# A change to a kernel

A Trainium2 kernel in raw Bass. Each change is traced through the code before it is run; then its result is given, and at the end why.

## The inputs

From the reference program:

~~~python
D_MODEL = 1024
BATCH = 1
SEQ = 256
DEPTH = 2
GDN_HEADS = 4
GDN_HEAD_DIM = 128
GDN_WIDTH = GDN_HEADS * GDN_HEAD_DIM
GDN_CONV = 4
GDN_CHUNK = 64
RWKV_HEADS = 8
RWKV_HEAD_DIM = 64
RWKV_WIDTH = RWKV_HEADS * RWKV_HEAD_DIM
RWKV_W_LORA = 64
RWKV_A_LORA = 64
RWKV_G_LORA = 128
RWKV_IN = 3 * RWKV_WIDTH + RWKV_W_LORA + RWKV_A_LORA + RWKV_G_LORA
SB_HEADS = 8
SB_HEAD_DIM = 64
SB_WIDTH = SB_HEADS * SB_HEAD_DIM
SB_BLOCK = 128
N_BRANCH = 3
IN_SPLITS = (3 * GDN_WIDTH, GDN_WIDTH, GDN_HEADS, GDN_HEADS, RWKV_IN, 3 * SB_WIDTH, N_BRANCH * D_MODEL)
D_IN = 3 * GDN_WIDTH + GDN_WIDTH + 2 * GDN_HEADS + RWKV_IN + 3 * SB_WIDTH + N_BRANCH * D_MODEL
D_FF_DENSE = 2816
N_EXPERTS = 8
TOP_K = 2
D_FF_EXPERT = 3584
N_DENSE_LAYERS = (DEPTH + 1) // 2
N_MOE_LAYERS = DEPTH // 2
RMS_EPS = 1e-6
GN_EPS = 64e-5
L2_EPS = 1e-6
kernel_name = "hybrid_gdn_rwkv7_stickbreak_moe"
~~~

The reference program's inputs, by name, type and shape:

~~~text
x: float32 [1, 256, 1024]
norm_mix_g: float32 [2, 1024]
w_in: float32 [2, 1024, 8456]
gdn_conv_w: float32 [2, 4, 1536]
gdn_a_log: float32 [2, 4]
gdn_dt_bias: float32 [2, 4]
gdn_norm_g: float32 [2, 128]
rwkv_mu: float32 [2, 1792]
rwkv_w0: float32 [2, 512]
rwkv_w2: float32 [2, 64, 512]
rwkv_a0: float32 [2, 512]
rwkv_a2: float32 [2, 64, 512]
rwkv_g2: float32 [2, 128, 512]
rwkv_k_k: float32 [2, 512]
rwkv_k_a: float32 [2, 512]
rwkv_r_k: float32 [2, 8, 64]
rwkv_ln_g: float32 [2, 512]
rwkv_ln_b: float32 [2, 512]
w_branch_gdn: float32 [2, 512, 1024]
w_branch_rwkv: float32 [2, 512, 1024]
w_branch_sb: float32 [2, 512, 1024]
w_out: float32 [2, 1024, 1024]
norm_ffn_g: float32 [2, 1024]
ffn_w_gate: float32 [1, 1024, 2816]
ffn_w_up: float32 [1, 1024, 2816]
ffn_w_down: float32 [1, 2816, 1024]
router_w: float32 [1, 1024, 8]
moe_w_gate: float32 [1, 8, 1024, 3584]
moe_w_up: float32 [1, 8, 1024, 3584]
moe_w_down: float32 [1, 8, 3584, 1024]
final_norm_g: float32 [1024]
~~~

## The kernel

This version passes the check below. Parts that the changes do not touch are left out, as marked.

~~~python
import math
from contextlib import ExitStack
import concourse.bass as bass
from concourse import mybir
F32 = mybir.dt.float32
I32 = mybir.dt.int32
ALU = mybir.AluOpType
ACT = mybir.ActivationFunctionType
AX_X = mybir.AxisListType.X
P = 128
D = 1024
KD = D // P
T = 256
NT = T // P
# ... lines 15 to 22 left out
FFD, FFE, NE = 2816, 3584, 8
# ... lines 24 to 27 left out
CAP = 80
MAX_PASSES = 2 * T // CAP + NE
MIN_PASSES = -(-2 * T // CAP)
# ... lines 31 to 47 left out
    def by(self, ins, n=1):
# ... lines 49 to 54 left out
def build(nc, a, out):
    ctx = ExitStack()
    with ctx:
# ... lines 58 to 66 left out
        x = sb("x", [P, NT, D])
        hn = sb("hn", [P, NT, D])
        hnT = sb("hnT", [P, KD, T])
        oT = sb("oT", [P, 3, GH, T])
        ident = sb("ident", [P, P])
# ... lines 72 to 75 left out
        before = sb("before", [P, P])
# ... lines 77 to 85 left out
        slots_iota = sb("slots_iota", [P, CAP])
# ... lines 87 to 95 left out
        stat = sb("stat", [P, 64])
# ... lines 97 to 110 left out
        def down_slot(n):
            lo = 2 * KH * HSLOT
            return pool[:, lo + 2 * n * D:lo + min(2 * n + (3 if n == 2 else 2), FB) * D].rearrange("p (f n) -> p f n", n=D)
        assert 2 * KH * HSLOT + FB * D <= MRING * SLOT
        banks = [ctx.enter_context(nc.psum_tensor(f"bank{i}", [P, 512], F32)) for i in range(8)]
        proj, B = banks[:2], banks[2:]
# ... lines 117 to 155 left out
        Av = region(512).rearrange("p (t j n) -> p t j n", t=NT, j=2)
        RU = region(512).rearrange("p (t j n) -> p t j n", t=NT, j=2)
        RC = region(512).rearrange("p (t j n) -> p t j n", t=NT, j=2)
        WcT = region(512).rearrange("p (b t j n) -> p b t j n", b=2, t=NT, j=2)
        Z = region(NCH * 256).rearrange("p (c j n) -> p c j n", c=NCH, j=2)
        Ec = region(16).rearrange("p (t j n) -> p t j n", t=NT, j=2)
        Dc = region(8).rearrange("p (j n) -> p j n", j=2)
        sv = region(1024).rearrange("p (t n) -> p t n", t=NT)
        sv_end = top[0]
        assert sv_end + 1024 <= hl_at
        KR = hn[:, 0, :].rearrange("p (t j k n) -> p t j k n", t=NT, j=2, k=2)
        BK = hn[:, 1, :].rearrange("p (t j k n) -> p t j k n", t=NT, j=2, k=2)
        y_tok = oT[:, 2].rearrange("p h t -> p (h t)").rearrange("p (t n) -> p t n", t=NT)
        top[0] = shared
        absz = region(1536).rearrange("p (b n) -> p b n", b=4)
        sp = region(1536).rearrange("p (b n) -> p b n", b=4)
        att = region(1536).rearrange("p (b n) -> p b n", b=4)
        top[0] = max(top[0], 2 * KH * HSLOT + FB * D)
        open_gate = region(OPEN * 2 * T).rearrange("p (m s t) -> p m s t", m=OPEN, s=2)
        mT_at = top[0]
        mT = region(KD * T).rearrange("p (j t) -> p j t", j=KD)
        gate = region(1024).rearrange("p (b n) -> p b n", b=2)
        mtmp = region(1024, sv_end).rearrange("p (b n) -> p b n", b=2)
        top[0] = MRING * SLOT
# ... lines 180 to 185 stand in the diff
        sel = region(NT * CAP).rearrange("p (t n) -> p t n", t=NT)
        selw = region(NT * CAP).rearrange("p (t n) -> p t n", t=NT)
        selwT = region(T)
        ye = hnT[:, 0:4, :].rearrange("p k t -> p (k t)")
        fgain = hnT[:, 4:8, :].rearrange("p k t -> p (k t)")
        rt = region(NT * 16 * NE).rearrange("p (t k e) -> p t k e", t=NT, k=16)
        rs = region(64)
        table = region(32)
        selb = region(NT * CAP).rearrange("p (t n) -> p t n", t=NT)
        pass_expert = sb("pass_expert", [1, 32], I32)
        upto = region(NE * NE).rearrange("p (e f) -> p e f", e=NE)
        steps_of = region(max(NE * NE, 16 * NE))
        vec_loaded = [sem(f"vec{l}_loaded") for l in range(DEPTH)]
        par_loaded = sem("par_loaded")
        x_loaded = [sem(f"x{t}_loaded") for t in range(NT)]
        fgain_loaded = sem("fgain_loaded")
        ident_ready = sem("ident_ready")
        consts_ready = sem("consts_ready")
        pool_step = sem("pool_step")
        vec_mm = sem("vec_mm")
        vec_ready = sem("vec_ready")
        slot_loaded = [sem(f"slot{i}_loaded") for i in range(MRING)]
        hid_loaded, dwn_loaded = slot_loaded[0:2 * KH], slot_loaded[2 * KH:2 * KH + 3]
        hid_used = sem("hidden_used")
        dwn_used = sem("down_used")
        out_stored = sem("out_stored")
# ... lines 212 to 226 left out
        for l in range(DEPTH):
# ... lines 228 to 245 left out
            if l == 0:
# ... lines 247 to 249 left out
                for f in range(0, FFD, SW):
                    it["ffn"].append((
                        add_load(tiled(a["ffn_w_gate"][0])[:, :, f:f + SW], (KD, SW), FFN_SLOTS),
                        add_load(tiled(a["ffn_w_up"][0])[:, :, f:f + SW], (KD, SW), FFN_SLOTS),
                        add_load(tiled(a["ffn_w_down"][0][f:f + SW, :]), (SW // P, D), FFN_SLOTS)))
# ... lines 255 to 360 left out
        xo_mm = sig("xo_mm", 4)
        xo_ready = sig("xo_ready", 4)
        ff_mm = sig("ff_mm", 22)
        ff_silu = sig("ff_silu", 22)
        ff_ready = sig("ff_ready", 22)
        down_mm = sig("down_mm", 12)
        fx_ready = sig("fx_ready", 2)
        once = [ff_mm, ff_silu, ff_ready, down_mm, fx_ready]
        logit_mm = sem("logit_mm")
        oneh_ready = sem("oneh_ready")
        rank_mm = sem("rank_mm")
        passes_ready = sem("passes_ready")
        sel_ready = sem("sel_ready")
        gather_mm = sem("gather_mm")
        xg_ready = sem("xg_ready")
        selT_mm = sem("selT_mm")
        selT_ready = sem("selT_ready")
        he_silu, he_ready, hid_mm, dwn_mm = ff_silu.handle, ff_ready.handle, proj_mm.handle, down_mm.handle
        ye_ready = sem("ye_ready")
        sc_mm = sem("sc_mm")
        sc_added = sem("sc_added")
        fin_ready = sem("fin_ready")
        frms_ready = sem("frms_ready")
        margin_ready = sem("margin_ready")
# ... lines 385 to 390 stand in the diff
            return ap.rearrange("p (m h n) -> p m h n", h=2, n=1 << b)[:, :, h, :]
        def rep(ap, n):
            return ap.unsqueeze(1).to_broadcast([ap.shape[0], n, ap.shape[1]])
        gate_at = lambda m: 21 + m if m < OPEN else 21 + 2 * m
        branch_at = lambda m: 21 + OPEN + m if m < OPEN else 22 + 2 * m
        norm_bank = lambda t, q: (B[4], B[5], B[0], B[1])[2 * t + q]
        freed = {}
        hid_base = DEPTH * proj_mm.per_layer
        ff_base = ff_ready.per_layer
        down_base = down_mm.per_layer
        block = ctx.enter_context(nc.Block())
        @block.gpsimd
        def _(gp):
            steps = [0]
            def link(ins):
                steps[0] += 1
                ins.then_inc(pool_step, 1)
                gp.wait_ge(pool_step, steps[0])
            def keep(dst, src, pattern, base, mult, op, fill=0.0):
                link(gp.affine_select(out=dst, in_=src, pattern=pattern, compare_op=op, fill=fill, base=base,
                                      channel_multiplier=mult))
            for i, v in enumerate((RMS_EPS, L2_EPS, GN_EPS)):
                link(gp.memset(eps_c[:, i:i + 1], v))
            link(gp.memset(ones[:], 1.0))
            gp.affine_select(out=ident[:], in_=ones[:], pattern=[[-1, P]], compare_op=ALU.is_equal, fill=0.0, base=0,
# ... lines 416 to 428 left out
            folded(eye[:], ident)
# ... lines 430 to 459 left out
            link(gp.iota(slots_iota[:], pattern=[[1, CAP]], base=0, channel_multiplier=0,
# ... lines 461 to 498 left out
        def _(pe):
# ... lines 500 to 585 left out
            def transposes_of_hn(l, half, t):
                xnorm_ready.wait(pe, l, 2 * half + t + 1)
                for q in range(2):
                    for k in range(4):
                        ins = pe.transpose(norm_bank(t, q)[:, k * P:(k + 1) * P],
                                           hn[:, t, (4 * q + k) * P:(4 * q + k + 1) * P], ident[:])
# ... lines 592 to 628 left out
            def deltanet(l, steps):
# ... lines 630 to 650 left out
                g = stat[:, 0:8]
# ... lines 652 to 659 left out
                for kind in range(2):
                    for t in range(NT):
                        for h in range(GH):
                            ins = pe.transpose(B[4 * kind + t][:, h * P:(h + 1) * P],
                                               qkv[:, 4 + 4 * kind + h, t * P:(t + 1) * P], ident[:])
# ... lines 665 to 738 left out
                for t in range(NT):
                    on_ready.wait(pe, l, t + 1)
                    for h in range(GH):
                        ins = pe.transpose(B[2 + t][:, h * P:(h + 1) * P], on[:, t, h, :], ident[:])
                    onT_mm.by(ins)
            def rwkv(l, projections, steps, gates):
# ... lines 745 to 770 left out
                for q in range(2):
# ... lines 772 to 781 left out
                    for t in range(NT):
                        for k in range(2):
# ... lines 784 to 789 left out
                            for s in range(2):
                                for j in range(2):
                                    ins = pe.transpose(bank[:, (2 * s + j) * P:(2 * s + j + 1) * P], srcs[s](j), ident[:])
# ... lines 793 to 882 left out
                for t in range(NT):
                    for j in range(RP):
                        ins = pe.transpose(B[1 + t][:, j * P:(j + 1) * P], y_tok[:, t, j * P:(j + 1) * P], ident[:])
# ... lines 886 to 1021 left out
            def routing():
# ... lines 1023 to 1029 left out
                    if t == 0:
                        xo_ready.wait(pe, 1, 2)
                        transposes_of_hn(1, 1, 1)
                ins.then_inc(logit_mm, 1)
                pe.wait_ge(oneh_ready, 1)
                oh = [rt[:, t, 0, :] for t in range(NT)]
                mm(B[5][:, 0:NE], before[:], oh[0], start=True, stop=True)
                mm(B[5][:, NE:2 * NE], before[:], oh[1], start=True, stop=False)
                mm(B[5][:, NE:2 * NE], ones[:], oh[0], start=False, stop=True)
                mm(B[5][:, 2 * NE:3 * NE], ones[:], oh[0], start=True, stop=False)
                mm(B[5][:, 2 * NE:3 * NE], ones[:], oh[1], start=False, stop=True).then_inc(rank_mm, 1)
            def columns_mm(bank, cs, w, rhs, start, stop):
                for h in range(2):
                    rows = slice(64 * h, 64 * h + 64)
                    ins = mm(bank[rows, cs], w[:, rows], rhs, start=start, stop=stop, skip_group_check=True)
                return ins
            def gather(i):
                pe.wait_ge(sel_ready, i + 1)
                for k in range(KD):
                    cs = slice((k % 4) * CAP, (k % 4 + 1) * CAP)
                    for t in range(NT):
                        ins = columns_mm(B[k // 4], cs, hn[:, t, k * P:(k + 1) * P], sel[:, t, :],
                                         start=(t == 0), stop=(t == NT - 1))
                    if k % 4 == 3:
                        ins.then_inc(gather_mm, 1)
            def selection_rows(i):
                for t in range(NT):
                    ins = pe.transpose(B[0][0:CAP, t * P:(t + 1) * P], selw[:, t, :], ident[:])
                ins.then_inc(selT_mm, 1)
            def experts():
                gather(0)
                pe.wait_ge(xg_ready, 1)
                selection_rows(0)
                pe.wait_ge(passes_ready, 1)
                n_pass = pe.value_load(pass_expert[0:1, 0:1], min_val=MIN_PASSES, max_val=MAX_PASSES)
                groups = (range(0, SPLIT), range(SPLIT, FB))
                hidden_banks = ((B[2], B[3]), (proj[0], proj[1]))
                with pe.Fori(0, n_pass) as i:
                    pe.wait_ge(xg_ready, i * 2 + 2)
                    pe.wait_ge(selT_ready, i + 1)
                    for half in range(2):
                        mm(B[4 + half][0:CAP, :], zeros[:, 0:CAP], zeros[:, :], start=True, stop=False,
                           skip_group_check=True)
                    with pe.Fori(0, NR) as j:
                        def slot_tiles(n, g):
                            kk, s = n // 2, n % 2
                            for k in range(2):
                                for f in groups[g]:
                                    at = f - groups[g][0]
                                    ins = columns_mm(hidden_banks[g][s], slice(at * CAP, (at + 1) * CAP),
                                                     hidden_slot(n)[:, k, f * P:(f + 1) * P], xgT[:, 2 * kk + k, :],
                                                     start=(kk == 0 and k == 0 and at == 0),
                                                     stop=(kk == KH - 1 and k == 1))
                            return ins
                        def hidden_arrived(n):
                            pe.wait_ge(hid_loaded[n], i * (16 * NR) + j * 16 + 16 * (slot_count[n] + 1))
                        def hidden():
# ... lines 1087 to 1091 left out
                            pe.wait_ge(sc_added, i * 4 + 4)
# ... lines 1093 to 1098 left out
                            n = 2 * KH - 2
                            hidden_arrived(n)
                            slot_tiles(n, 0)
                            hidden_arrived(n + 1)
                            slot_tiles(n + 1, 0).then_inc(hid_mm, 1)
                            slot_tiles(n, 1).then_inc(hid_used, 1)
                            slot_tiles(n + 1, 1).then_inc(hid_used, 1)
                        def down(g):
                            pe.wait_ge(he_ready, i * (2 * NR) + j * 2 + (ff_base + g + 3))
                            for f in groups[g]:
                                n, at = min(f // 2, 2), f - 2 * min(f // 2, 2)
                                if at == 0:
                                    pe.wait_ge(dwn_loaded[n],
                                               i * (16 * NR) + j * 16 + 16 * (slot_count[2 * KH + n] + 1))
                            for half in range(2):
                                for f in groups[g]:
                                    n, at = min(f // 2, 2), f - 2 * min(f // 2, 2)
                                    ins = mm(B[4 + half][0:CAP, :], heT[:, f, :],
                                             down_slot(n)[:, at, half * 512:half * 512 + 512], start=False, stop=False,
                                             skip_group_check=True)
                                if g == 1:
                                    ins.then_inc(dwn_mm, 1)
                                elif half == 1:
                                    ins.then_inc(dwn_used, 1)
# ... lines 1123 to 1131 stand in the diff
                                pe.wait_ge(ye_ready, i * 2 + (max(half, t) + 1))
# ... lines 1133 to 1139 stand in the diff
                pe.transpose(proj[1][:, 0:V_ROWS], vec_rows[0:V_ROWS, l, :], ident[0:V_ROWS, 0:V_ROWS]).then_inc(vec_mm, 1)
            pe.wait_ge(ident_ready, 1)
            for l in range(DEPTH):
                first_projections(l)
                rw_steps, sb_steps, gate_steps = rwkv_projections(l), sb_projections(l), gate_projections(l)
                deltanet(l, rw_steps)
                rwkv(l, rw_steps, sb_steps, gate_steps)
                attention(l, gate_steps)
                merge(l, gate_steps)
                if l == 0:
                    dense_ffn(l)
                else:
                    routing()
                    experts()
        @block.scalar
        def _(act):
            steps = [0]
            def link(ins):
                steps[0] += 1
                ins.then_inc(act_step, 1)
                act.wait_ge(act_step, steps[0])
            A = act.activation
            def ln_exp_tables():
                act.preload_act_table_set("natural_log_exp_and_others")
            def rms(l, half):
                ln_exp_tables()
                for t in range(NT):
# ... lines 1167 to 1172 left out
                    ins = A(hn[:, t, :], x[:, t, :], ACT.Square, accum_out=stat[:, 32 + t:33 + t])
                    link(ins)
                    link(A(stat[:, 34 + t:35 + t], stat[:, 32 + t:33 + t], ACT.Ln, scale=1.0 / D, bias=eps_c[:, 0:1]))
                    rms_ready.by(A(stat[:, 36 + t:37 + t], stat[:, 34 + t:35 + t], ACT.Exp, scale=-0.5))
            def stage_steps(l, first, n, i0):
                for i in range(n):
# ... lines 1179 to 1181 left out
                    raw_ready.by(A(stage[:, (i0 + i) % 2, :, 4:260],
                                   proj_view(l, first + i), ACT.Copy))
                    yield
            def sb_steps(l):
                for i in range(4):
                    proj_mm.wait(act, l, 15 + i + 1)
                    qk_ready.by(A(qkT[:, 2 * i:2 * i + 2, :], proj_view(l, 15 + i), ACT.Copy,
                                  scale=0.125 if i < 2 else 1.0))
                    yield
                for t in range(NT):
                    proj_mm.wait(act, l, 19 + t + 1)
                    sv_ready.by(A(sv[:, t, :], proj[(l * proj_mm.per_layer + 19 + t) % 2][:, :], ACT.Copy))
# ... lines 1194 to 1199 left out
            def solver(l, run):
                for g in range(2):
                    x0_mm.wait(act, l, 2 * run + g + 1)
                    x0_ready.by(A(XX[:, g, 0], B[2 + g][:, 0:T].rearrange("p (i n) -> p i n", i=4), ACT.Copy))
                for b in range(1, 6):
                    for g in range(2):
                        n = 10 * run + 2 * (b - 1) + g
                        y_mm.wait(act, l, n + 1)
                        y_ready.by(A(Y[:, 4 * g:4 * g + 4, :], B[g][:, 0:T].rearrange("p (i n) -> p i n", i=4), ACT.Copy))
            def deltanet(l, raws):
# ... lines 1210 to 1217 left out
                square_ready.by(A(square[:, :, :], qkv[:, 0:8, :], ACT.Square))
# ... lines 1219 to 1221 left out
                A(stat[:, 60:64], head_scalars[:, l, 0, :], ACT.Exp)
                ba_abs.wait(act, l, 1)
                link(A(sc[:, 16:32], sc[:, 16:32], ACT.Exp, scale=-1.0))
# ... lines 1225 to 1243 left out
                for t in range(NT):
# ... lines 1245 to 1247 left out
                    uw_ready.by(A(U[:, t], B[t][:, :].rearrange("p (h n) -> p h n", h=GH), ACT.Copy))
                for t in range(NT):
                    uw_mm.wait(act, l, 2 + t + 1)
                    uw_ready.by(A(wT[:, t], B[2 + t][:, :].rearrange("p (t h n) -> p t h n", t=NT, h=GH), ACT.Copy,
                                  scale=-1.0))
                for t in range(NT):
                    o_mm.wait(act, l, t + 1)
                    osq_ready.by(A(on[:, t], B[t][:, :].rearrange("p (h n) -> p h n", h=GH), ACT.Square))
# ... lines 1256 to 1258 left out
                    link(A(stat[:, 44 + 4 * t:48 + 4 * t], stat[:, 44 + 4 * t:48 + 4 * t], ACT.Ln, scale=1.0 / P,
                           bias=eps_c[:, 0:1]))
                    ors_ready.by(A(stat[:, 44 + 4 * t:48 + 4 * t], stat[:, 44 + 4 * t:48 + 4 * t], ACT.Exp, scale=-0.5))
            def rwkv(l, raws, sbs):
# ... lines 1263 to 1284 left out
                krs_ready.by(A(rsq[:, :, :], rsq[:, :, :], ACT.Exp, scale=-0.5))
                all_of(raws)
                for q in range(2):
                    for t in range(NT):
                        for j in range(2):
# ... lines 1290 to 1295 left out
                            A(E[:, t, j, 2, :], bank[:, 0:P], ACT.Exp, scale=-1.0)
# ... lines 1297 to 1300 left out
                    for t in range(NT):
                        for k in range(2):
                            bank = (B[4], B[5], B[0], B[1])[2 * t + k]
                            tk_mm.wait(act, l, 4 * q + 2 * t + k + 1)
                            if k == 0:
                                A(TK[:, t, 0, :], bank[:, 0:T], ACT.Copy)
                                tk_ready.by(A(TK[:, t, 1, :], bank[:, T:2 * T], ACT.Copy, scale=-1.0))
                            else:
                                tk_ready.by(A(TK[:, t, 2:4, :], bank[:, :].rearrange("p (k n) -> p k n", k=2), ACT.Copy))
# ... lines 1310 to 1312 left out
                    av_ready.by(A(Av[:, :, :, :], B[0][:, :].rearrange("p (t j n) -> p t j n", t=NT, j=2), ACT.Copy))
                    rw_mm.wait(act, l, 2 * q + 1)
                    for b in range(2):
                        rw_ready.by(A(WcT[:, b], B[2 + b][:, 0:T].rearrange("p (t j n) -> p t j n", t=NT, j=2), ACT.Copy))
                    rw_mm.wait(act, l, 2 * q + 2)
                    rw_ready.by(A(RU[:, :, :, :], B[1][:, :].rearrange("p (t j n) -> p t j n", t=NT, j=2), ACT.Copy))
                    for t in range(NT):
                        ry_mm.wait(act, l, 2 * q + t + 1)
                        ry_ready.by(A(y_tok[:, t, q * T:(q + 1) * T], (B[5], B[0])[t][:, 0:T], ACT.Copy))
# ... lines 1322 to 1324 left out
                ysq_ready.by(A(ysq[:, :, :], y_tok[:, :, :], ACT.Square))
                yvar_ready.wait(act, l, 1)
                link(A(sc[:, 160:176], sc[:, 160:176], ACT.Ln, scale=1.0 / 64, bias=eps_c[:, 2:3]))
                yrs_ready.by(A(sc[:, 160:176], sc[:, 160:176], ACT.Exp, scale=-0.5))
            def attention(l):
                ob_ready.wait(act, l, 2)
                def log1p(h):
# ... lines 1332 to 1335 left out
                    link(A(absz[:, h % 4, :], absz[:, h % 4, :], ACT.Exp, scale=-1.0))
# ... lines 1337 to 1340 left out
                for j in range(4):
# ... lines 1342 to 1350 left out
                    oc_ready.by(A(oT[:, 2, j, :], B[4 + j % 2][:, 0:T], ACT.Copy))
# ... lines 1352 to 1366 left out
            for l in range(DEPTH):
                rms(l, 0)
                act.wait_ge(vec_ready, l + 1)
                raws, sbs = stage_steps(l, 8, 7, 6), sb_steps(l)
                deltanet(l, raws)
                rwkv(l, raws, sbs)
                attention(l)
                merge(l)
                rms(l, 1)
                if l == 0:
                    dense_ffn(l)
            act.wait_ge(margin_ready, 1)
            A(rs[:, 8:10], rs[:, 4:6], ACT.Exp).then_inc(marg_exp, 1)
            act.wait_ge(passes_ready, 1)
            n_pass = act.value_load(pass_expert[0:1, 0:1], min_val=MIN_PASSES, max_val=MAX_PASSES)
            with act.Fori(0, n_pass) as i:
                for r in range(NR):
                    act.wait_ge(hid_mm, i * NR + (hid_base + r + 1))
                    A(sge[:, 0:SPLIT, :], B[2][:, 0:SPLIT * CAP].rearrange("p (f n) -> p f n", f=SPLIT),
                      ACT.Silu).then_inc(he_silu, 1)
                    act.wait_ge(hid_used, i * (2 * KH * NR) + (2 * KH * (r + 1)))
                    A(sge[:, SPLIT:FB, :], proj[0][:, 0:(FB - SPLIT) * CAP].rearrange("p (f n) -> p f n", f=FB - SPLIT),
                      ACT.Silu).then_inc(he_silu, 1)
                for half in range(2):
# ... lines 1391 to 1402 stand in the diff
            def link(ins):
                steps[0] += 1
                ins.then_inc(dve_step, 1)
                v.wait_ge(dve_step, steps[0])
            tt, ts, stt = v.tensor_tensor, v.tensor_scalar, v.scalar_tensor_tensor
            heads = lambda bank: bank.rearrange("p (h n) -> p h n", h=4)
            def vec(l, row, n=1):
                return vecs[:, l, row:row + n]
            def scaled(l, half, t):
                rms_ready.wait(v, l, 2 * half + t + 1)
                xnorm_ready.by(ts(hn[:, t, :], x[:, t, :], stat[:, 36 + t:37 + t], None, ALU.mult))
            def turned(l, half, t):
                for q in range(2):
                    hnT_mm.wait(v, l, 4 * half + 2 * t + q + 1)
                    hnT_ready.by(tt(hnT[:, 4 * q:4 * q + 4, t * P:(t + 1) * P], heads(norm_bank(t, q)[:, :]),
                                    over(vec(l, (V_NMG, V_NFG)[half] + 4 * q, 4), P), ALU.mult))
            def lerp_steps(l):
                for at, i in enumerate(RW_ORDER):
                    raw_ready.wait(v, l, 6 + at + 1)
                    b = (6 + at) % 2
                    link(tt(hl[:, 2 * i:2 * i + 2, :], stage[:, b, :, 3:259], stage[:, b, :, 4:260], ALU.subtract))
                    for s in range(2):
                        ins = stt(hl[:, 2 * i + s, :], hl[:, 2 * i + s, :], vec(l, V_MU + 2 * i + s),
                                  stage[:, b, s, 4:260], ALU.mult, ALU.add)
# ... lines 1427 to 1451 left out
            def deltanet(l, lerps):
                link(v.memset(stage[:, :, :, 0:4], 0.0))
                for i in range(6):
                    raw_ready.wait(v, l, i + 1)
                    for tap in range(4):
                        for s in range(2):
# ... lines 1458 to 1460 left out
                            if tap == 0:
                                ins = ts(qkv[:, j, :], src, w, None, ALU.mult)
                            else:
                                ins = stt(qkv[:, j, :], src, w, qkv[:, j, :], ALU.mult, ALU.add)
# ... lines 1465 to 1474 left out
                link(ts(w[:, 1], ba[:, :, 0:4], -1.0, None, ALU.mult))
                ba_abs.by(stt(sc[:, 16:32], sc[:, 0:16], -1.0, sc[:, 0:16], ALU.mult, ALU.max))
                ba_ln.wait(v, l, 1)
                link(stt(sc[:, 32:48], sc[:, 0:16], 0.0, sc[:, 16:32], ALU.max, ALU.add))
                sp3 = sc[:, 32:48].rearrange("p (k t h) -> p k t h", k=2, t=NT)
                g_ready.by(stt(stat[:, 0:8].rearrange("p (t h) -> p t h", t=NT), sp3[:, 0], -1.0,
                               rep(stat[:, 60:64], NT), ALU.mult, ALU.mult))
# ... lines 1482 to 1487 left out
                stt(th(88), lnk, -0.5, G, ALU.mult, ALU.add)
                stt(th(80), lnq, -0.5, G, ALU.mult, ALU.add)
                stt(th(96), lnk, -0.5, G, ALU.mult, ALU.subtract)
                link(ts(th(112), sp3[:, 1], -1.0, None, ALU.mult))
                tt(th(88), th(88), th(112), ALU.add)
                ts(th(80), th(80), -0.5 * math.log(P), None, ALU.add)
                link(tt(th(104), th(96), Gt, ALU.add))
                scal_ready.by(v.memset(stat[:, 63:64], 0.0))
# ... lines 1496 to 1515 left out
                for c in range(NCH):
# ... lines 1517 to 1522 left out
                    if c < NCH - 1:
# ... lines 1524 to 1526 left out
                        for h in range(GH if c else 0):
                            ins = stt(S[:, h, :], S[:, h, :], sc[:, 64 + 4 * c + h:65 + 4 * c + h],
                                      B[5][:, h * P:(h + 1) * P], ALU.mult, ALU.add)
                        s_ready.by(ins)
                for t in range(NT):
                    osq_ready.wait(v, l, t + 1)
                    oss_ready.by(v.tensor_reduce(stat[:, 44 + 4 * t:48 + 4 * t], on[:, t], AX_X, ALU.add))
                    ors_ready.wait(v, l, t + 1)
                    on_ready.by(tt(on[:, t], heads(B[t][:, :]), over(stat[:, 44 + 4 * t:48 + 4 * t], P), ALU.mult))
                next(lerps)
                for t in range(NT):
                    onT_mm.wait(v, l, t + 1)
                    zt_ready.wait(v, l, 2)
                    oa_ready.by(stt(oT[:, 0, :, t * P:(t + 1) * P], heads(B[2 + t][:, :]), vec(l, V_GNG),
                                    zT[:, :, t * P:(t + 1) * P], ALU.mult, ALU.mult))
            def rwkv(l, lerps):
# ... lines 1543 to 1553 left out
                link(stt(rtmp2[:, :, :], aT[:, :, :], -1.0, over(vec(l, V_KA, 4), T), ALU.add, ALU.mult))
                tt(rtmp[:, :, :], r, over(vec(l, V_RK, 4), T), ALU.mult)
                link(stt(k, rtmp2[:, :, :], 1.0, k, ALU.add, ALU.mult))
# ... lines 1557 to 1613 left out
                link(ts(sc[:, 144:160], sc[:, 144:160], 1.0 / 64, None, ALU.mult))
# ... lines 1615 to 1620 left out
                for t in range(NT):
                    ynT_mm.wait(v, l, t + 1)
                    for j in range(RP):
                        ins = ts(rtmp[:, j, t * P:(t + 1) * P], B[1 + t][:, j * P:(j + 1) * P], vec(l, V_LNG + j),
# ... lines 1625 to 1631 left out
            def attention(l):
                opens = ((0,), (1,), (2,), (3,))
                for j in range(4):
                    for h in (2 * j, 2 * j + 1):
# ... lines 1636 to 1638 left out
                        sp_raw.by(stt(sp[:, h % 4, :], B[h % 4][:, 0:384], 0.0, absz[:, h % 4, :], ALU.max, ALU.add))
# ... lines 1640 to 1684 left out
            def routing():
                V = lambda k: rt[:, :, k, :]
                col = lambda k: rs[:, 2 * k:2 * k + 2]
                for t in range(NT):
                    link(ts(rt[:, t, 9, :], slots_iota[:, 0:NE], -1.0, float(NE), ALU.mult, ALU.add))
                square = [P, NE, NE]
                link(tt(upto, over(slots_iota[:, 0:NE], NE), rep(slots_iota[:, 0:NE], NE), ALU.is_ge))
                marks = -(-T // CAP)
                link(ts(table[:, 0:marks], slots_iota[:, 0:marks], float(CAP), 0.5, ALU.mult, ALU.add))
# ... lines 1694 to 1702 left out
                link(stt(V(4), V(3), NEG, V(1), ALU.mult, ALU.add))
                first_of_greatest(V(4), col(1), V(5))
                tt(col(2), col(1), col(0), ALU.subtract).then_inc(margin_ready, 1)
                tt(V(0), V(3), V(5), ALU.add).then_inc(oneh_ready, 1)
                v.wait_ge(marg_exp, 1)
                link(ts(col(5), col(4), 1.0, None, ALU.add))
# ... lines 1709 to 1715 left out
                link(ts(rt[:, 0, 6, 0:1], rt[:, 0, 6, 0:1], 1.0, None, ALU.max))
# ... lines 1717 to 1720 left out
                for t in range(NT):
                    link(stt(rt[:, t, 10, :], rt[:, 0, 8, :], float(CAP), B[5][:, NE * t:NE * t + NE], ALU.mult, ALU.add))
# ... lines 1723 to 1725 left out
            def pass_table():
                ended = steps_of[0:1, 0:MAX_PASSES * NE].rearrange("p (i e) -> p i e", i=MAX_PASSES)
                link(tt(ended, over(slots_iota[0:1, 0:MAX_PASSES], NE), rep(rt[0:1, 0, 7, :], MAX_PASSES), ALU.is_ge))
                link(v.tensor_reduce(table[0:1, 1:MAX_PASSES + 1], ended, AX_X, ALU.add))
                link(v.tensor_copy(table[0:1, 0:1], rt[0:1, 0, 7, NE - 1:NE]))
                link(ts(table[0:1, 1:MAX_PASSES + 1], table[0:1, 1:MAX_PASSES + 1], float(NE - 1), None, ALU.min))
                link(ts(table[0:1, MAX_PASSES + 1:MAX_PASSES + 2], table[0:1, 0:1], -1.0, None, ALU.add))
                v.tensor_copy(pass_expert[0:1, 0:MAX_PASSES + 2], table[0:1, 0:MAX_PASSES + 2]).then_inc(passes_ready, 1)
                v.wait_ge(passes_ready, 1)
            def places(i):
                for t in range(NT):
                    p1, p2 = rs[:, 16 + t:17 + t], rs[:, 18 + t:19 + t]
                    w1, w2 = rs[:, 12 + t:13 + t], rs[:, 14 + t:15 + t]
                    ts(sel[:, t, :], slots_iota[:], p1, None, ALU.is_equal)
                    ts(selw[:, t, :], slots_iota[:], p1, w1, ALU.is_equal, ALU.mult)
                    ts(selb[:, t, :], slots_iota[:], p2, w2, ALU.is_equal, ALU.mult).then_inc(seld, 1)
                    v.wait_ge(seld, i * 4 + (2 * t + 1))
                    stt(sel[:, t, :], slots_iota[:], p2, sel[:, t, :], ALU.is_equal, ALU.add)
                    ins = tt(selw[:, t, :], selw[:, t, :], selb[:, t, :], ALU.add)
                    if t == 0:
                        ins.then_inc(seld, 1)
                ins.then_inc(sel_ready, 1)
                v.wait_ge(sel_ready, i + 1)
                ts(rs[:, 16:20], rs[:, 16:20], -float(CAP), None, ALU.add).then_inc(seld, 1)
                v.wait_ge(seld, i * 4 + 4)
            def gathered(i):
                for q in range(2):
                    v.wait_ge(gather_mm, i * 2 + (q + 1))
                    tt(xgT[:, 4 * q:4 * q + 4, :], B[q][:, 0:4 * CAP].rearrange("p (k n) -> p k n", k=4),
                       over(vec(1, V_NFG + 4 * q, 4), CAP), ALU.mult).then_inc(xg_ready, 1)
            def selection_rows(i):
                v.wait_ge(selT_mm, i + 1)
                v.tensor_copy(selwT[0:CAP, :], B[0][0:CAP, 0:T]).then_inc(selT_ready, 1)
            def experts():
                v.memset(rs[:, 61:62], 0.0).then_inc(sc_added, 4)
# ... lines 1761 to 1770 stand in the diff
                           B[3][:, 0:SPLIT * CAP].rearrange("p (f n) -> p f n", f=SPLIT), ALU.mult).then_inc(he_ready, 1)
                        v.wait_ge(he_silu, i * (2 * NR) + (ff_base + 2 * r + 2))
                        tt(heT[:, SPLIT:FB, :], sge[:, SPLIT:FB, :],
                           proj[1][:, 0:(FB - SPLIT) * CAP].rearrange("p (f n) -> p f n", f=FB - SPLIT),
# ... lines 1775 to 1788 stand in the diff
                v.tensor_copy(vecs[:, l, 0:V_ROWS], proj[1][:, 0:V_ROWS]).then_inc(vec_ready, 1)
                v.wait_ge(vec_ready, l + 1)
                turned(l, 0, 0)
                scaled(l, 0, 1)
                turned(l, 0, 1)
                lerps = lerp_steps(l)
                deltanet(l, lerps)
                rwkv(l, lerps)
                attention(l)
                merge(l)
                if l == 0:
# ... lines 1800 to 1810 stand in the diff
                sp_.dma_start(x[:, t, :], a["x"][0, t * P:(t + 1) * P, :]).then_inc(x_loaded[t], 16)
            def vectors(l):
                for name, row, n in (("norm_mix_g", V_NMG, 8), ("norm_ffn_g", V_NFG, 8), ("rwkv_mu", V_MU, 14),
                                     ("rwkv_a0", V_A0, 4), ("rwkv_k_k", V_KK, 4), ("rwkv_k_a", V_KA, 4),
                                     ("rwkv_ln_g", V_LNG, 4), ("rwkv_ln_b", V_LNB, 4), ("gdn_norm_g", V_GNG, 1)):
                    sp_.dma_start(vec_rows[row:row + n, l, :],
                                  a[name][l].rearrange("(r n) -> r n", n=P)).then_inc(vec_loaded[l], 16)
                sp_.dma_start(vec_rows[V_RK:V_RK + 4, l, :],
                              a["rwkv_r_k"][l].rearrange("(r h) n -> r (h n)", h=2)).then_inc(vec_loaded[l], 16)
                sp_.dma_start(vec_rows[V_CONV:V_CONV + 48, l, :],
                              a["gdn_conv_w"][l].rearrange("i (r n) -> (i r) n", n=P)).then_inc(vec_loaded[l], 16)
            def load(n):
                src, _, s, _, former = loads[n]
                if former is not None:
                    sp_.wait_ge(*freed[former])
                if n == L[0]["ffn_first"]:
                    merge_step.wait(sp_, 0, 12)
                if n >= L[0]["ffn_first"] and former is None and (s + 1) * SLOT > mT_at:
                    xo_mm.wait(sp_, 0, 4)
                sp_.dma_start(weights(n), src).then_inc(slot_loaded[s], 16)
            load(0)
            vectors(0)
            for n in range(1, RING):
                load(n)
            vectors(1)
            for l in range(DEPTH):
                sp_.dma_start(lora[0:64, l, :], a["rwkv_w2"][l]).then_inc(par_loaded, 16)
                sp_.dma_start(lora[64:128, l, :], a["rwkv_a2"][l]).then_inc(par_loaded, 16)
                sp_.dma_start(g2[:, l, :], a["rwkv_g2"][l]).then_inc(par_loaded, 16)
                sp_.dma_start(w0[:, l, :], a["rwkv_w0"][l].partition_broadcast(P)).then_inc(par_loaded, 16)
                sp_.dma_start(head_scalars[:, l, 0, :], a["gdn_a_log"][l].partition_broadcast(P)).then_inc(par_loaded, 16)
                sp_.dma_start(head_scalars[:, l, 1, :], a["gdn_dt_bias"][l].partition_broadcast(P)).then_inc(par_loaded, 16)
            sp_.dma_start(router_w[:], a["router_w"][0].rearrange("(k p) n -> p k n", p=P)).then_inc(par_loaded, 16)
            for n in range(RING, n_loads):
                load(n)
            def hidden_load(n, e, col):
# ... lines 1847 to 1849 left out
                sp_.dma_start(hidden_slot(n), src).then_inc(hid_loaded[n], 16)
            def down_load(n, e, rows):
                src = a["moe_w_down"][0, e, rows, :].rearrange("a (f p) n -> p (a f) n", p=P)
                sp_.dma_start(down_slot(n), src).then_inc(dwn_loaded[n], 16)
            def down_rows(n):
                return 2 * n * P, (3 if n == 2 else 2) * P
            oc_ready.wait(sp_, DEPTH - 1, 4)
            for n in range(RING, MRING):
                if slot_last[n] is not None:
                    sp_.wait_ge(*freed[slot_last[n]])
# ... lines 1860 to 1863 left out
            for ring in [None] + sorted(range(RING), key=lambda n: slot_last[n]):
                if ring is not None:
                    sp_.wait_ge(*freed[slot_last[ring]])
# ... lines 1867 to 1871 left out
                        fetched.append(n)
            assert len(fetched) == 2 * KH
            sp_.wait_ge(passes_ready, 1)
            sp_.dma_start(fgain, a["final_norm_g"].partition_broadcast(P)).then_inc(fgain_loaded, 16)
            def later_round(e, col, hid, dwn):
                for n in range(2 * KH):
                    sp_.wait_ge(hid_used, hid + (n + 1))
                    hidden_load(n, bass.ds(e, 1), bass.ds(col, FB * P))
                for n in range(3):
                    if n < 2:
                        sp_.wait_ge(dwn_used, dwn + 1)
                    else:
                        sp_.wait_ge(dwn_mm, dwn * 2 + (down_base + 2))
                    lo, size = down_rows(n)
                    down_load(n, bass.ds(e, 1), bass.ds(col + lo, size))
            def rest_of_pass(i, e):
                with sp_.Fori(0, NR - 1) as j:
                    later_round(e, j * (FB * P) + FB * P, i * (2 * KH * NR) + j * (2 * KH), i * NR + j)
            more = sp_.value_load(pass_expert[0:1, MAX_PASSES + 1:MAX_PASSES + 2], min_val=MIN_PASSES - 1,
                                  max_val=MAX_PASSES - 1)
            with sp_.Fori(0, more) as i:
                e = sp_.value_load(pass_expert[0:1, bass.ds(i + 1, 1)], min_val=0, max_val=NE - 1)
                rest_of_pass(i, e)
                e = sp_.value_load(pass_expert[0:1, bass.ds(i + 2, 1)], min_val=0, max_val=NE - 1)
# ... lines 1896 to 1905 stand in the diff
_INS = ['x', 'norm_mix_g', 'w_in', 'gdn_conv_w', 'gdn_a_log', 'gdn_dt_bias', 'gdn_norm_g', 'rwkv_mu', 'rwkv_w0',
        'rwkv_w2', 'rwkv_a0', 'rwkv_a2', 'rwkv_g2', 'rwkv_k_k', 'rwkv_k_a', 'rwkv_r_k', 'rwkv_ln_g', 'rwkv_ln_b',
        'w_branch_gdn', 'w_branch_rwkv', 'w_branch_sb', 'w_out', 'norm_ffn_g', 'ffn_w_gate', 'ffn_w_up', 'ffn_w_down',
        'router_w', 'moe_w_gate', 'moe_w_up', 'moe_w_down', 'final_norm_g']
def kernel(**inputs):
    import numpy as _np
    import concourse.bacc as _bacc
    from concourse import mybir as _mybir
    from concourse.bass_utils import run_bass_kernel_spmd as _run
    nc = _bacc.Bacc("TRN2", target_bir_lowering=False, num_devices=1)
    arrays, args = {}, {}
    for name in _INS:
        arr = _np.ascontiguousarray(inputs[name])
        arrays[f"in_{name}_dram"] = arr
        args[name] = nc.dram_tensor(f"in_{name}_dram", arr.shape, _mybir.dt.from_np(arr.dtype), kind="ExternalInput").ap()
    out = nc.dram_tensor("out_0_dram", (1, T, D), F32, kind="ExternalOutput").ap()
    build(nc, args, out)
    r = _run(nc, [arrays], core_ids=[0])
    return r.results[0]["out_0_dram"]
~~~

## The check

Each version is built for the chip and then run in the instruction-level simulator with its race detector on. The run must end, and the outputs must be finite and agree with the reference within bounds. A version can fail by a data race, a semaphore race, a deadlock, NaN or inf, wrong values, a read of memory that it has not written, or a refusal by the build. The simulator fills memory that was never written with NaN and refuses most reads of bytes that still belong to an earlier tile.

## Change 1, to the kernel above

~~~diff
--- before.py
+++ after.py
@@ -180,6 +180,8 @@
         ffT = region(22 * T).rearrange("p (j t) -> p j t", j=22)
         sg = region(512).rearrange("p (b n) -> p b n", b=2)
         top[0] = MRING * SLOT
+        xf = pool[:, 0:NT * D].rearrange("p (t n) -> p t n", t=NT)
+        xs = pool[:, NT * D:2 * NT * D].rearrange("p (t n) -> p t n", t=NT)
         xgT = region(KD * CAP).rearrange("p (k n) -> p k n", k=KD)
         heT = region(FB * CAP).rearrange("p (j n) -> p j n", j=FB)
         sge = region(FB * CAP).rearrange("p (j n) -> p j n", j=FB)
@@ -385,6 +387,7 @@
         seld = sem("sel_parts_ready")
         all_added = sem("all_added")
         marg_exp = sem("marg_exp")
+        fin0_ready, xf_ready = marg_exp, oneh_ready
         def over(ap, n):
             return ap.unsqueeze(2).to_broadcast([ap.shape[0], ap.shape[1], n])
         def side(ap, b, h):
@@ -1123,9 +1126,6 @@
                         hidden()
                         down(0)
                         down(1)
-                    pe.wait_ge(sc_added, i * 4 + 4)
-                    gather(i + 1)
-                    pe.wait_ge(xg_ready, i * 2 + 4)
                     for half in range(2):
                         for t in range(NT):
                             if half or t == 0:
@@ -1133,7 +1133,9 @@
                             ins = mm((B[0], B[1], proj[0], proj[1])[t + 2 * half][:, :], selwT[0:CAP, t * P:(t + 1) * P],
                                      ye[0:CAP, half * 512:half * 512 + 512], start=True, stop=True)
                             ins.then_inc(sc_mm, 1)
-                    pe.wait_ge(sc_added, i * 4 + 5)
+                    pe.wait_ge(sc_added, i * 4 + 6)
+                    gather(i + 1)
+                    pe.wait_ge(xg_ready, i * 2 + 3)
                     selection_rows(i + 1)
             def vectors(l):
                 pe.wait_ge(vec_loaded[l], 16 * 11)
@@ -1391,12 +1393,15 @@
                     act.wait_ge(dwn_mm, i * (2 * NR) + (down_base + 2 * NR - 1 + half))
                     A(ye[0:CAP, half * 512:half * 512 + 512], B[4 + half][0:CAP, :], ACT.Copy).then_inc(ye_ready, 1)
             ln_exp_tables()
-            act.wait_ge(all_added, 1)
             for t in range(NT):
-                ins = A(hn[:, t, :], x[:, t, :], ACT.Square, accum_out=stat[:, 32 + t:33 + t])
+                act.wait_ge(all_added, t + 1)
+                ins = A(xs[:, t, :], x[:, t, :], ACT.Square, accum_out=stat[:, 32 + t:33 + t])
             link(ins)
             link(A(stat[:, 34:36], stat[:, 32:34], ACT.Ln, scale=1.0 / D, bias=eps_c[:, 0:1]))
             A(stat[:, 36:38], stat[:, 34:36], ACT.Exp, scale=-0.5).then_inc(frms_ready, 1)
+            act.wait_ge(frms_ready, 1)
+            act.wait_ge(xf_ready, 2)
+            A(xf[:, 0, :], xf[:, 0, :], ACT.Copy, scale=stat[:, 36:37]).then_inc(fin0_ready, 1)
         @block.vector
         def _(v):
             steps = [0]
@@ -1761,10 +1766,11 @@
                 v.memset(rs[:, 62:63], 0.0).then_inc(he_ready, 2)
                 places(0)
                 pass_table()
-                n_pass = v.value_load(pass_expert[0:1, 0:1], min_val=MIN_PASSES, max_val=MAX_PASSES)
+                more = v.value_load(pass_expert[0:1, MAX_PASSES + 1:MAX_PASSES + 2], min_val=MIN_PASSES - 1,
+                                    max_val=MAX_PASSES - 1)
                 gathered(0)
                 selection_rows(0)
-                with v.Fori(0, n_pass) as i:
+                def one_pass(i, last):
                     for r in range(NR):
                         v.wait_ge(he_silu, i * (2 * NR) + (ff_base + 2 * r + 1))
                         tt(heT[:, 0:SPLIT, :], sge[:, 0:SPLIT, :],
@@ -1775,14 +1781,18 @@
                            ALU.mult).then_inc(he_ready, 1)
                         if r == 1:
                             places(i + 1)
-                    gathered(i + 1)
                     for half in range(2):
                         for t in range(NT):
                             v.wait_ge(sc_mm, i * 4 + (2 * half + t + 1))
                             cs = slice(half * 512, half * 512 + 512)
                             ins = tt(x[:, t, cs], x[:, t, cs], (B[0], B[1], proj[0], proj[1])[t + 2 * half][:, :], ALU.add)
-                            ins.then_inc(sc_added, 1)
-                    selection_rows(i + 1)
+                            ins.then_inc(all_added if last and half else sc_added, 1)
+                    if not last:
+                        gathered(i + 1)
+                        selection_rows(i + 1)
+                with v.Fori(0, more) as i:
+                    one_pass(i, False)
+                one_pass(more, True)
             for l in range(DEPTH):
                 scaled(l, 0, 0)
                 v.wait_ge(vec_mm, l + 1)
@@ -1800,11 +1810,14 @@
                     dense_ffn(l)
             routing()
             experts()
-            v.memset(rs[:, 60:61], 0.0).then_inc(all_added, 1)
-            v.wait_ge(frms_ready, 1)
             v.wait_ge(fgain_loaded, 16)
             for t in range(NT):
-                stt(x[:, t, :], x[:, t, :], stat[:, 36 + t:37 + t], fgain, ALU.mult, ALU.mult).then_inc(fin_ready, 1)
+                v.wait_ge(all_added, t + 1)
+                ins = tt(xf[:, t, :], x[:, t, :], fgain, ALU.mult)
+            ins.then_inc(xf_ready, 1)
+            v.wait_ge(xf_ready, 2)
+            v.wait_ge(frms_ready, 1)
+            ts(xf[:, 1, :], xf[:, 1, :], stat[:, 37:38], None, ALU.mult).then_inc(fin_ready, 1)
         @block.sync
         def _(sp_):
             for t in range(NT):
@@ -1896,10 +1909,9 @@
                 later_round(e, 0, i * (2 * KH * NR) + (2 * KH * (NR - 1)), i * NR + (NR - 1))
             e = sp_.value_load(pass_expert[0:1, bass.ds(more + 1, 1)], min_val=0, max_val=NE - 1)
             rest_of_pass(more, e)
-            sp_.wait_ge(fin_ready, 1)
-            sp_.dma_start(out[0, 0:P, :], x[:, 0, :]).then_inc(out_stored, 16)
-            sp_.wait_ge(fin_ready, 2)
-            sp_.dma_start(out[0, P:T, :], x[:, 1, :]).then_inc(out_stored, 16)
+            for t in range(NT):
+                sp_.wait_ge(*((fin0_ready, 2), (fin_ready, 1))[t])
+                sp_.dma_start(out[0, t * P:(t + 1) * P, :], xf[:, t, :]).then_inc(out_stored, 16)
             sp_.wait_ge(out_stored, 32)
         for name, s in signals:
             assert s.given == s.per_layer * (1 if s in once else DEPTH), (name, s.given, s.per_layer)
~~~

### Trace

1. The diff, hunk by hunk.
 - Views: `xf` = pool columns 0..2047 and `xs` = pool columns 2048..4095, aliasing the expert weight slots.
 - Semaphores: `fin0_ready` is `marg_exp`, and `xf_ready` is `oneh_ready`.
 - TensorE, end of pass: the `sc_added` wait, `gather(i + 1)` and a wait on `xg_ready` move behind the four scatter matmul groups. The thresholds become `i * 4 + 6` and `i * 2 + 3`.
 - ScalarE tail: `all_added` is awaited per t, Square writes `xs`, and a new Copy scales `xf[:, 0]`.
 - VectorE experts: the loop runs over `more`, with `one_pass(more, True)` peeled. `gathered(i + 1)` and `selection_rows(i + 1)` move after the adds and are skipped when `last`. The last half-1 adds increment `all_added`.
 - VectorE tail: `xf` = x times `fgain`, then `xf[:, 1]` is scaled.
 - Sync: the stores take `xf`.

2. Do the new views lie over live bytes? Hidden slots occupy `pool[0:2 * KH * HSLOT]`, and the region names after `top[0] = MRING * SLOT` lie beyond. The writers of `xs` and `xf` wait for `all_added`, or follow the `sc_mm` waits on VectorE. `sc_mm` comes from matmuls issued after the pass's last hidden and down matmuls, and the Trainium skill's TensorE page has MATMULs start and complete in program order. The weight DMAs were awaited by those matmuls through `hid_loaded`. Sync issues no load after `rest_of_pass(more, e)`, whose loads the last pass consumes. The bytes are dead when overwritten.

3. Can the reused semaphores be met by the wrong increment? `oneh_ready` gets 1 in `routing()` from VectorE, and its second increment comes from the tail product, also on VectorE. The TensorE wait for 1 is long past by then. `marg_exp` gets 1 from ScalarE before the passes and 2 from ScalarE's final Copy, while VectorE's wait for 1 sits in `routing()`. Each semaphore keeps one incrementing engine, so the values 1 and 2 are distinct events.

4. Does `all_added` count correctly? In the last pass `all_added if last and half else sc_added` gives `sc_added` two increments (half 0) and `all_added` two (half 1, t = 0 then 1). ScalarE and VectorE wait for `t + 1`. At value 1 both halves of `x[:, 0]` are added, because the half-0 add precedes it on VectorE's FIFO. At value 2 `x[:, 1]` is complete. The tail finds its operands.

5. Are the tail's operands ordered? ScalarE waits `frms_ready` 1 before using `stat[:, 36:37]` as scale, and `xf_ready` 2 before reading `xf[:, 0]`. VectorE waits `xf_ready` 2 and `frms_ready` 1 before its in-place scaling of `xf[:, 1]`. Sync waits `fin0_ready` 2 and `fin_ready` 1. All operands are SBUF fp32, legal for both engines. The two engines touch different halves of `xf`.

6. Banks at the moved gather, pass i = 0. `sc_added` starts at 4. Half 0 takes it to 6 once VectorE has read B[0] and B[1]. TensorE waits for 6, then `gather(1)` writes B[0] and B[1]. VectorE is meanwhile reading proj[0] and proj[1] for half 1, which are other banks. `sel_ready` 2 was given by `places(1)` at r == 1. `gathered(1)` then reads B[0] and raises `xg_ready` from 2 to 3, and TensorE's wait for `0 * 2 + 3` passes before `selection_rows(1)` overwrites B[0]. No bank conflict there.

7. A middle pass, i = 3. `sc_added` starts at 16, and half 0 gives 18 = 3 * 4 + 6. `xg_ready` stands at 8 = 2 * 3 + 2 when the pass begins; `gathered(4)` makes it 9 and 10. TensorE waits for 9, then at the next pass top for 10. `selT_ready` reaches 5 from `selection_rows(4)`, matching the wait `i + 1` with i = 4. Middle passes balance.

8. The last pass. How many trips does each engine make? TensorE keeps `n_pass = pe.value_load(pass_expert[0:1, 0:1]...` and `with pe.Fori(0, n_pass) as i:`; no hunk changes them. VectorE reads entry `MAX_PASSES + 1`, which `pass_table` sets to entry 0 minus 1. So more = n_pass - 1, and TensorE's last trip has i = more. With n_pass = 7 (MIN_PASSES = ceil(512/80) = 7), more = 6.

9. Last-trip counts for more = 6. `sc_added` before the pass is 4 + 6 * 4 = 28, and half 0 makes it 30 = 6 * 4 + 6, so TensorE passes that wait. `gather(7)` needs `sel_ready` 8; `places(7)` ran at r == 1 of the peeled pass, because that call is not under `if not last`. So the gather issues. Next stands `pe.wait_ge(xg_ready, i * 2 + 3)`, i.e. 15.

10. Who can bring `xg_ready` to 15? Its only printed increment is in `gathered`, two per call. The calls are `gathered(0)` and, in the loop for i = 0..5, `gathered(1)` to `gathered(6)`. That is seven calls, value 14. The peeled pass skips `gathered(7)` by `if not last:`. In general the final value is 2 * more + 2 against a wait for 2 * more + 3. Nothing after `experts()` on VectorE touches `xg_ready`, so the wait is never met.

11. Does another guard skip that wait on the last trip? The TensorE hunk puts it unconditionally in the loop body, followed by `selection_rows(i + 1)`. There is no condition on i and no peeled TensorE pass. The other engines finish, and the output stores can even complete since they need no more from TensorE, but the TensorE stream stays blocked and the run does not end.

12. Weighing. The aliased views, the shared semaphores and the moved bank reads close. The unmet `xg_ready` wait in TensorE's final trip is certain for any number of passes and any schedule. The forecast is a hang at the end of the last pass.

Verdict before the run: it deadlocks (chance of passing: 3 in 100).

### Result

The version deadlocked.

~~~text
DeadlockException: Deadlock detected!
simulate(): machine quiescent with 9 timeline(s) still parked — deadlock:
  The program has branches, so an instruction said to be still to come may never run.
  Core 0: PE is stuck at I-6123 (Matmult, kernel.py:1060): xg_ready (Sem243) is 16 and must be >= 17. Everything found on this core that adds to it has run; DVE I-8517 (TensorTensor, kernel.py:1759) is the last in program order.
  Core 0: ACT is stuck at I-9263 (EventSemaphore, just after kernel.py:1404): barrier_Pool_Activation_PE_DVE_SP_release (Sem97) is 0 and must be >= 1. PL I-9272 (EventSemaphore) would add 4, but comes 1 instruction after I-9271, where PL is stuck.
  Core 0: DVE is stuck at I-9267 (EventSemaphore, just after kernel.py:1820): barrier_Pool_Activation_PE_DVE_SP_release (Sem97) is 0 and must be >= 1. PL I-9272 (EventSemaphore) would add 4, but comes 1 instruction after I-9271, where PL is stuck.
  Core 0: PL is stuck at I-9271 (EventSemaphore, just after kernel.py:491): barrier_Pool_Activation_PE_DVE_SP_gather (Sem96) is 3 and must be >= 4. PE I-9264 (Drain) would add 1, but comes 5 instructions after I-6123, where PE is stuck.
  Core 0: SP is stuck at I-9269 (EventSemaphore, just after kernel.py:1914): barrier_Pool_Activation_PE_DVE_SP_release (Sem97) is 0 and must be >= 1. PL I-9272 (EventSemaphore) would add 4, but comes 1 instruction after I-9271, whe
~~~

## Trying a fix

Steps 8 to 11 found this fault. PE I-6123 is blocked by the unmet wait: 17 is 2 * more + 3 and 16 is 2 * more + 2, so this run has more = 7, not step 8's example of 6. The other engines wait at the closing barrier.

~~~diff
--- before.py
+++ after.py
@@ -1065,8 +1065,9 @@
                 selection_rows(0)
                 pe.wait_ge(passes_ready, 1)
-                n_pass = pe.value_load(pass_expert[0:1, 0:1], min_val=MIN_PASSES, max_val=MAX_PASSES)
+                more = pe.value_load(pass_expert[0:1, MAX_PASSES + 1:MAX_PASSES + 2], min_val=MIN_PASSES - 1,
+                                     max_val=MAX_PASSES - 1)
                 groups = (range(0, SPLIT), range(SPLIT, FB))
                 hidden_banks = ((B[2], B[3]), (proj[0], proj[1]))
-                with pe.Fori(0, n_pass) as i:
+                def one_pass(i, last):
                     pe.wait_ge(xg_ready, i * 2 + 2)
                     pe.wait_ge(selT_ready, i + 1)
@@ -1134,8 +1135,12 @@
                                      ye[0:CAP, half * 512:half * 512 + 512], start=True, stop=True)
                             ins.then_inc(sc_mm, 1)
-                    pe.wait_ge(sc_added, i * 4 + 6)
-                    gather(i + 1)
-                    pe.wait_ge(xg_ready, i * 2 + 3)
-                    selection_rows(i + 1)
+                    if not last:
+                        pe.wait_ge(sc_added, i * 4 + 6)
+                        gather(i + 1)
+                        pe.wait_ge(xg_ready, i * 2 + 3)
+                        selection_rows(i + 1)
+                with pe.Fori(0, more) as i:
+                    one_pass(i, False)
+                one_pass(more, True)
             def vectors(l):
                 pe.wait_ge(vec_loaded[l], 16 * 11)
~~~

TensorE now peels its last pass as VectorE does, so both stop at `gathered(more)`: `xg_ready` ends at 2 * more + 2 and no later wait exists. Counts indexed by `i` still hold with `i = more`. The risks are left-out lines inside `hidden()` that may dislike being built twice, and a race in the tail's reused semaphores or aliased pool that the hang hid. Both look small. Chance of passing: 86 in 100.

The patched version passed the check.

The pass confirms that the peeled TensorE pass closes the hang, and no race showed in the tail's reused semaphores or the aliased pool; the patched version was not run on a chip. The patch cures the fault and keeps all of the change, with no wait added. It gives up the single copy of TensorE's pass body. By the counts, calling `gathered(i + 1)` in VectorE's peeled pass would also meet the wait, but it was not run and takes back part of the skip.

## Why change 1 failed

A threshold above the total of all increments is never met, on a chip's TensorE as in the simulator; the Trainium skill's page on debugging hangs lists an unsatisfiable semaphore wait as a cause. In the first kernel VectorE's loop also made `n_pass` trips and called `gathered(i + 1)` on each, so TensorE's wait of `i * 2 + 4` was met on the last trip too.

The trace in hindsight. The forecast was right. Step 10 decided it, with steps 8 and 11, by a general form that holds for any number of passes. One slip is in step 1: on VectorE `selection_rows(i + 1)` already stood after the adds before the change, and of the two calls only `gathered(i + 1)` moved there; nothing in the forecast rests on it. Step 5's last sentence holds for the two scalings only: VectorE's products write both halves of `xf`, and the wait for `xf_ready` 2 orders ScalarE's Copy after them. Step 11's remark that the other engines finish is borne out: they are parked at the barrier after their own code, and sync passed its `out_stored` wait. No second fault was named, and none showed. The patched version keeps the views, the shared semaphores and the middle-pass order of steps 2 to 7.

To carry over. When an engine's last pass skips a call, count the total increments of every semaphore that the call raises against the highest threshold that any engine awaits on it.
